# A change to a kernel

A Trainium2 kernel in raw Bass. Each change is traced through the code before it is run; then its result is given, and at the end why.

## The inputs

From the reference program:

~~~python
D_MODEL = 1024
BATCH = 1
SEQ = 128
DEPTH = 2
DEC_BATCH = 1
DEC_SEQ = 256
PAST_LEN = 128
GRID_W = 64
N_EVEN = (DEPTH + 1) // 2
N_ODD = DEPTH // 2
H_RET = 4
RET_DK = 128
RET_DV = 128
RET_W = H_RET * RET_DV
RET_CHUNK = 128
H_DIFF = 4
DIFF_QK = 64
DIFF_V = 128
DIFF_W = H_DIFF * DIFF_V
Q_BLOCK = 128
ROPE_BASE = 10000.0
HY_BANDS = 16
HY_EMB = 1 + 2 * HY_BANDS
HY_FH = 64
HY_DECAY_TARGET = 1e-2
HY_FAST = 0.3
HY_SLOW = 1.5
HY_SHIFT = 0.05
N_EXPERTS = 16
N_GROUPS = 4
TOP_K = 2
D_FF_EXPERT = 512
ALPHA = (2 * DEPTH) ** 0.25
BETA = (8 * DEPTH) ** -0.25
LN_EPS = 1e-5
kernel_name = 'hybrid_retention_diffattn_hyena_moe_diffusion_step'
~~~

The reference program's inputs, by name, type and shape:

~~~text
x_prompt: float32 [1, 128, 1024]
x_sample: float32 [1, 256, 1024]
cache_diff_k: float32 [1, 1, 128, 4, 128]
cache_diff_v: float32 [1, 1, 128, 4, 128]
state_ret_fwd: float32 [1, 1, 4, 128, 128]
state_ret_bwd: float32 [1, 1, 4, 128, 128]
c: float32 [1, 1024]
c_ctx: float32 [1024]
ada_w: float32 [2, 1024, 6144]
ada_b: float32 [2, 6144]
ln_w: float32 [2, 2, 1024]
ln_b: float32 [2, 2, 1024]
ev_w_in: float32 [1, 1024, 3584]
ev_w_out: float32 [1, 1024, 1024]
ret_decay_fwd: float32 [1, 4]
ret_decay_bwd: float32 [1, 4]
ret_gn_w: float32 [1, 512]
diff_lambda: float32 [1, 4, 64]
diff_subln_w: float32 [1, 128]
hy_w_in: float32 [1, 1024, 3072]
hy_conv_w: float32 [1, 3, 3072]
hy_conv_b: float32 [1, 3072]
hy_ffn_w1: float32 [1, 33, 64]
hy_ffn_b1: float32 [1, 64]
hy_ffn_w2: float32 [1, 64, 64]
hy_ffn_b2: float32 [1, 64]
hy_ffn_w3: float32 [1, 64, 2048]
hy_freq: float32 [1, 64]
hy_filter_bias: float32 [1, 1024]
hy_w_out: float32 [1, 1024, 1024]
router_w: float32 [1024, 16]
router_bias: float32 [16]
moe_w_gate: float32 [2, 16, 1024, 512]
moe_w_up: float32 [2, 16, 1024, 512]
moe_w_down: float32 [2, 16, 512, 1024]
~~~

## The kernel

This version passes the check below. Parts that the changes do not touch are left out, as marked.

~~~python
import math
from contextlib import ExitStack
import concourse.bass as bass
from concourse import mybir
import numpy as np
F32 = mybir.dt.float32
I32 = mybir.dt.int32
ACT = mybir.ActivationFunctionType
ALU = mybir.AluOpType
AX = mybir.AxisListType.X
P = 128
D = 1024
KT = D // P
NT = 3
T = NT * P
CTX = P
H = 4
EV_CHUNKS = 7
NE = 16
NG = 4
FT = 4
BLK = 64
HALF = 256
MAX_BLOCKS = NE + 2 * T // BLK
HY_T = 24
FH = 64
EMB = 33
ALPHA = 4 ** 0.25
EPS = 1e-5
LAM_INIT = 0.8 - 0.6 * math.exp(0.0)
QK_SCALE = 64 ** -0.5
BIG = 1e30
ROUND = 1.5 * 2.0 ** 23
TWO_PI_HI = 6.28125
TWO_PI_LO = 2 * math.pi - 6.28125
RING = 6
CHUNK = 4096
STAGING = RING - 1
ADA_ORDER = [(0, 0), (0, 1), (0, 3), (0, 2), (0, 4), (0, 5), (1, 0), (1, 1), (1, 2), (1, 3), (1, 4), (1, 5)]
COLUMN_PAIRS = [p for p in ADA_ORDER if p[1] not in (2, 5)]
GATE_PAIRS = [p for p in ADA_ORDER if p[1] in (2, 5)]
def pair_chunks(layer, q):
    return [("ada", layer, 2 * q), ("ada", layer, 2 * q + 1)]
def matrix_chunks(name, first, last):
    return [(name, 0, c) for c in range(first, last)]
BEFORE = (pair_chunks(0, 0) + pair_chunks(0, 1) + matrix_chunks("ev_in", 0, 3) + pair_chunks(0, 3) + matrix_chunks("ev_in", 3, 7)
          + pair_chunks(0, 2) + pair_chunks(0, 4) + matrix_chunks("ev_out", 0, 2) + pair_chunks(0, 5))
BETWEEN = (pair_chunks(1, 0) + pair_chunks(1, 1) + pair_chunks(1, 2) + pair_chunks(1, 3) + matrix_chunks("hy_in", 0, 6)
# ... lines 49 to 52 left out
CHUNKS = MOE1 + 3 * NE
def ring_slots():
    slots = [i % STAGING for i in range(len(BEFORE))] + [i % RING for i in range(3 * NE)]
    slots += [i % STAGING for i in range(len(BETWEEN))] + [i % RING for i in range(3 * NE)]
    seen = [0] * RING
    held, full, before = [None] * RING, [], []
    for n, slot in enumerate(slots):
        seen[slot] += 1
        full.append(16 * seen[slot])
        before.append(held[slot])
        held[slot] = n
    return slots, full, before
SLOT, FULL, PREVIOUS = ring_slots()
K_ID, K_TRI, K_ONE, K_KEYG, K_KEYE, K_WF, K_LEFT, K_J = 0, 128, 256, 384, 388, 404, 407, 408
K_N = 409
M_RELF, M_RELB, M_MF, M_MB, M_XI, M_XB, M_RC, M_RS, M_DC, M_DS = (
    0, 128, 256, 384, 512, 640, 768, 1024, 1280, 1408)
M_N = 1536
DFT_N = 1280
def constants():
# ... lines 73 to 94 left out
    for tile in range(2):
        t = np.arange(tile * P, tile * P + P)
        for width, c0, s0 in ((128, M_RC, M_RS), (64, M_DC, M_DS)):
            quarter = width // 4
            inv = (10000.0 ** (-np.arange(quarter, dtype=np.float32) / quarter)).astype(np.float32)
            for a, pos in enumerate((t // 64, t % 64)):
                ang = (pos[:, None].astype(np.float32) * inv[None, :]).astype(np.float64)
                for two in range(2):
# ... lines 103 to 106 left out
    for n, base, tiles in ((n_ctx, 0, 1), (n_smp, 256, 2)):
        for k, trig in enumerate((np.cos, np.sin)):
            for tile in range(tiles):
                width = tiles * P
# ... lines 111 to 125 left out
def trunk_program(nc, a, out):
    ctx = ExitStack()
    with ctx:
        def sb(name, shape, dt=F32):
            return ctx.enter_context(nc.sbuf_tensor(name, shape, dt))
        def sem(name):
            return ctx.enter_context(nc.semaphore(name))
        ring = sb("ring", [P, RING, CHUNK])
        x = sb("x", [P, NT, D])
        hT = sb("hT", [P, KT, T])
        arena = sb("arena", [P, 19456])
        keep = sb("keep", [P, K_N])
        small = sb("small", [P, 1664])
        idx = sb("idx", [P, 2 * NT], I32)
        table = sb("table", [1, NE + 1], I32)
        ada_bias = sb("ada_bias", [P, 512])
        bank = [ctx.enter_context(nc.psum_tensor(f"bank{i}", [P, 512], F32))[:, :] for i in range(8)]
        slots = nc.dram_tensor("slot_rows", [(MAX_BLOCKS + 2) * BLK, D], F32).ap()
        gates = nc.dram_tensor("gate_rows", [2, 2, 2, D], F32).ap()
        def at(off, *dims, rows=P, src=arena):
            n = math.prod(dims)
            v = src[0:rows, off:off + n]
            if len(dims) == 2:
                return v.rearrange("p (a b) -> p a b", b=dims[1])
            if len(dims) == 3:
                return v.rearrange("p (a b c) -> p a b c", b=dims[1], c=dims[2])
            return v
        top = [0]
        def tiny(*dims, rows=P):
            off = top[0]
            top[0] += math.prod(dims)
            return at(off, *dims, rows=rows, src=small)
        ident = keep[:, K_ID:K_ID + P]
        tri = keep[:, K_TRI:K_TRI + P]
        ones = keep[:, K_ONE:K_ONE + P]
        xf = x[:, :, :].rearrange("p t d -> p (t d)")
        hf = hT[:, :, :].rearrange("p k t -> p (k t)")
        router_w = tiny(KT, NE)
        router_b = tiny(NE)
        condT = tiny(KT * 2 + 64)
        modT = tiny(48, 2)
        gn_w = tiny(512)
        lam_in = tiny(4, 64)
        subln = tiny(P)
        decay = tiny(2 * H)
        lg = tiny(2 * H)
        lgt = tiny(4, 2 * H)
        g_chunk = tiny(2 * H)
        zeta = tiny(2, H)
        lam = tiny(4)
        stats = tiny(NT, 12)
        mv = tiny(NT, 2)
        sd = tiny(NT)
        rstd = tiny(NT)
        nmr = tiny(NT)
        hy_cols = tiny(104)
        ffn_cols = tiny(3, rows=FH)
        mod_rows = [ring[:, STAGING, q * 512:(q + 1) * 512] for q in range(6)]
        cond_rows = at(18432, P, rows=16)
        hy_rows = at(18560, P, rows=104)
        proj = at(0, NT, EV_CHUNKS, 512)
        QR, KR, VR, GR, QD, KD, VD = range(EV_CHUNKS)
        mixc = at(12288, M_N)
        qdT = at(10752, H, T)
        kdT = at(12288, H, T)
        ckT = at(13824, H, P)
        cv = at(14336, H, P)
        decay_T = at(14848, H, P)
        xi_f = at(15360, H, P)
        xi_b = at(15872, H, P)
        s0 = at(16384, 2, H, P)
        s1 = at(17408, 2, H, P)
        s_out = at(18432, 2, H, P)
        zeros = at(18432, D, rows=BLK)
        decay_bwd = s1[:, 0]
        qrT = at(0, H, T, src=hf)
        krT = at(1536, H, T, src=hf)
        rope_tmp = at(0, 512, src=xf)
        qxi = at(0, 4, H, P, src=xf)
        kz23 = at(2048, 2, 512, src=xf)
        ck_raw = at(2560, 512, src=xf)
        probs = at(0, 2, 2, 384, src=xf)
        adiff = at(1536, 2, 384, src=xf)
        adT = at(2304, 2, 384, src=xf)
        h_tok = at(0, NT, D)
        slot_in = at(3072, 512)
        slot_inT = at(4096, FT, 2, BLK)
        gu_rows = at(4608, 512)
        silu_g = at(5120, FT, BLK)
        act_T = at(5632, FT, BLK)
        slot_out = at(7168, 512)
        picked = at(8192, NT, 2, D)
        x0T = at(0, KT, T)
        ufT = at(3072, KT, T)
# ... lines 220 to 233 left out
        LN_AT = [(0, 4096), (14336, None), (6144, 10240), (14336, None)]
        R0 = 9000
        def rt(k, *dims):
            return at(R0 + 48 * k, *dims)
# ... lines 238 to 261 left out
        cond_act, condT_mm, condT_rdy = sem("cond_act"), sem("condT_mm"), sem("condT_ready")
        ada_mm, mod_row, modT_mm, modT_rdy = sem("ada_mm"), sem("mod_row"), sem("modT_mm"), sem("modT_ready")
        gate_out = [sem(f"gate_out{n}") for n in range(4)]
        xT_mm, hT_act, hT_dve = sem("xT_mm"), sem("hT_act"), sem("hT_dve")
        lg_rdy, tab_act, tab_dve = sem("lg_ready"), sem("tab_act"), sem("tab_dve")
# ... lines 267 to 282 left out
        MS = [{n: sem(f"{n}_{layer}") for n in (
            "row_in", "rowT_mm", "rowT", "gu_mm", "gu_out", "guT_mm", "silu", "act", "down_mm", "slot_evac",
            "slot_stored")} for layer in range(2)]
        fmm, farg, fsin = sem("filter_mm"), sem("filter_arg"), sem("filter_sin")
        hyc_mm, hyc = sem("hycols_mm"), sem("hycols")
# ... lines 288 to 299 left out
        OUT_DMAS = 4
        def cols(w, c):
            return w[:, c * 512:(c + 1) * 512].rearrange("(k p) n -> p k n", p=P)
        def chunk_of(n):
            return BEFORE[n] if n < MOE0 else BETWEEN[n - HYBRID1]
        def chunk_at(*what):
            return BEFORE.index(what) if what in BEFORE else HYBRID1 + BETWEEN.index(what)
        def chunk_src(n):
            name, layer, c = chunk_of(n)
            return cols(a[{"ada": "ada_w", "ev_in": "ev_w_in", "ev_out": "ev_w_out", "hy_in": "hy_w_in", "hy_out": "hy_w_out"}[name]][layer], c)
        def used(n):
            name, layer, c = chunk_of(n)
            if name == "ada":
                return ada_mm, ADA_ORDER.index((layer, c // 2)) + 1
            if name == "ev_in":
                return proj_mm, NT * (c + 1)
            if name == "hy_in":
                return hy_mm, 4 * (c + 1)
            return mix_mm[0 if name == "ev_out" else 1], NT * (c + 1)
        def full(n):
            return ring_full[SLOT[n]], FULL[n]
        def slot8(n):
            return ring[:, SLOT[n], :].rearrange("p (k n) -> p k n", k=KT)
        def slot4(n):
            return ring[:, SLOT[n], :].rearrange("p (k n) -> p k n", k=FT)
        def expert_matrix(sp, layer, e, s, j):
            src = a[("moe_w_gate", "moe_w_up", "moe_w_down")[j]][layer].rearrange("e d f -> (e d) f")
            rows = D if j < 2 else 512
            src = src[bass.ds(e * rows, rows), :].rearrange("(k p) n -> p k n", p=P)
            dst = slot8(s + j) if j < 2 else slot4(s + j)
            sp.dma_start(dst, src).then_inc(ring_full[SLOT[s + j]], 16)
        block = ctx.enter_context(nc.Block())
        def counter(eng, name, value):
            reg = eng.alloc_register(name)
            eng.reg_mov(reg, value)
            return reg
        def wait_counted(eng, semaphore, reg, step):
            eng.wait_ge(semaphore, reg)
            eng.reg_add(reg, reg, step)
        def ln_rows(pool, n):
            off = LN_AT[n][0]
            l, s = n // 2, n % 2
            g = at(off, 2, D)
            pool.wait_ge(gate_out[n], 32)
            for group in range(2):
                pool.dma_start(g[:, group, :], gates[l, s, group:group + 1, :].to_broadcast([P, D])).then_inc(lnrow_in, 16)
            pool.dma_start(at(off + 2 * D, D), a["ln_w"][l, s:s + 1, :].to_broadcast([P, D])).then_inc(lnrow_in, 16)
            pool.dma_start(at(off + 3 * D, D), a["ln_b"][l, s:s + 1, :].to_broadcast([P, D])).then_inc(lnrow_in, 16)
        def ln_sum(n, t):
            r = LN_AT[n][1]
            return picked[:, t, 0, :] if r is None else at(r + t * D, D)
        def pool_ln(pool, n):
            b = at(LN_AT[n][0] + 3 * D, D)
            pool.wait_ge(ln_w, n + 1)
            pool.tensor_tensor(x[:, 0, :], ln_sum(n, 0), b, ALU.add).then_inc(x_rdy, 1)
        def pool_gates(pool, n):
            l, q = GATE_PAIRS[n]
            pool.wait_ge(mod_row, ADA_ORDER.index((l, q)) + 1)
            for odd in range(2):
                pool.dma_start(gates[l, n % 2, :, odd * 512:odd * 512 + 512],
                               mod_rows[q][odd * 64:odd * 64 + 2, :]).then_inc(gate_out[n], 16)
        def pool_moe(pool, l):
            S = MS[l]
            pool.wait_ge(idx_rdy, 2 * (l + 1))
            pool.wait_ge(htok_act, 6 * (l + 1))
            if l == 0:
                pool.wait_ge(zeroed, 16 * ZERO_DMAS)
            for r in range(2):
                for t in range(NT):
                    pool.indirect_dma_start(slots[:, :], bass.IndirectOffsetOnAxis(ap=idx[:, r * NT + t:r * NT + t + 1], axis=0),
                                            h_tok[:, t, :], None).then_inc(scattered, 16)
            pool.wait_ge(table_rdy, l + 1)
            blocks = pool.value_load(table[0:1, NE:NE + 1], min_val=NE, max_val=MAX_BLOCKS)
            pool.wait_ge(scattered, 16 * 6 * (l + 1))
            def row_halves(block):
                for half in range(2):
                    pool.dma_start(slot_in[half * BLK:(half + 1) * BLK, :],
                                   slots[bass.ds(block * BLK, BLK), half * 512:half * 512 + 512]).then_inc(S["row_in"], 16)
            row_halves(0)
            if l == 1:
                pool_gates(pool, 3)
                ln_rows(pool, 3)
            with pool.Fori(1, blocks + 1) as b:
                pool.wait_ge(S["rowT_mm"], b)
                row_halves(b)
            pool.wait_ge(S["row_in"], blocks * 32 + 32)
            pool.wait_ge(S["slot_stored"], blocks * 32 + 32)
            pool.wait_ge(S["rowT"], blocks + 1)
            pool.tensor_tensor(idle, wsel[:, 0, 0:1], wsel[:, 0, 0:1], ALU.add).then_inc(idle_set, 1)
            pool.wait_ge(idle_set, l + 1)
            for t in range(NT):
                for r in range(2):
                    pool.indirect_dma_start(picked[:, t, r, :], None, slots[:, :],
                                            bass.IndirectOffsetOnAxis(ap=idx[:, r * NT + t:r * NT + t + 1], axis=0)).then_inc(gathered[t], 16)
        def hy_half_loads(pool, half):
            for k in range(2):
                pool.dma_start(w3[half][:, k, :], a["hy_ffn_w3"][0][:, k * D + half * 512:k * D + half * 512 + 512]).then_inc(taps_in[half], 16)
            pool.dma_start(win[half], a["c_win"][:, half * 512:half * 512 + 512].rearrange("(t p) n -> p t n", p=P)).then_inc(taps_in[half], 16)
        ROPED = (QR, KR, QD, KD)
        def act_proj_count(c):
            return sum(1 if k in ROPED else NT for k in range(c + 1))
        def dve_proj_count(c):
            return sum(2 if k in ROPED else 0 for k in range(c + 1))
        def act_ada(act, l, q, b):
            act.wait_ge(ada_mm, ADA_ORDER.index((l, q)) + 1)
            act.activation(mod_rows[q], b, ACT.Copy).then_inc(mod_row, 1)
        def pe_condition(pe):
            pe.wait_ge(cond_act, 1)
            pe.transpose(bank[7][:, 0:16], cond_rows, ident[0:16, 0:16]).then_inc(condT_mm, 1)
            pe.wait_ge(condT_rdy, 1)
        def pe_ada(pe, l, q, b):
            chunks = [chunk_at("ada", l, 2 * q + odd) for odd in range(2)]
            for n in chunks:
                pe.wait_ge(*full(n))
            for k in range(KT):
                for odd, n in enumerate(chunks):
                    pe.matmul(b[64 * odd:64 * odd + 64, :], condT[:, 2 * k:2 * k + 64], slot8(n)[:, k, :],
                              start=k == 0, stop=False)
            for odd in range(2):
                i = 12 * l + 2 * q + odd
                last = pe.matmul(b[64 * odd:64 * odd + 64, :], ident[:, i:i + 1].to_broadcast([P, 64]), ada_bias[:, :], start=False, stop=True)
            last.then_inc(ada_mm, 1)
        def pe_ada_columns(pe, l, q, b):
            pe.wait_ge(mod_row, ADA_ORDER.index((l, q)) + 1)
            for j in range(4):
                last = pe.transpose(b[:, j * P:(j + 1) * P], mod_rows[q][:, j * P:(j + 1) * P], ident)
            last.then_inc(modT_mm, 1)
        def dve_ada_columns(dve, l, q, b):
            dve.wait_ge(modT_mm, COLUMN_PAIRS.index((l, q)) + 1)
            src = b.rearrange("p (j o s) -> p o j s", j=4, o=2)[:, :, :, 0:2]
            dst = modT[:, 8 * q:8 * q + 8, :].rearrange("p (o j) g -> p o j g", o=2)
            if q in (0, 3):
                dve.tensor_copy(dst, src).then_inc(modT_rdy, 1)
            else:
                dve.tensor_scalar(dst, src, 1.0, None, ALU.add).then_inc(modT_rdy, 1)
        def pe_modulate(pe, m):
            for k in range(KT):
                if k >= 4:
                    pe.wait_ge(hT_dve if k % 2 else hT_act, 4 * m + (k - 4) // 2 + 1)
                for t in range(NT):
                    if k == 0 and m > 0:
                        pe.wait_ge(x_rdy, NT * (m - 1) + t + 1)
                    last = pe.transpose(bank[3 + k % 4][:, t * P:(t + 1) * P], x[:, t, k * P:(k + 1) * P], ident)
                last.then_inc(xT_mm, 1)
        def pe_projections(pe):
            pe.wait_ge(hT_act, 4)
            pe.wait_ge(hT_dve, 4)
            for c in range(EV_CHUNKS):
                n = chunk_at("ev_in", 0, c)
                pe.wait_ge(*full(n))
                if c >= 2:
                    pe.wait_ge(proj_act, act_proj_count(c - 2))
                    pe.wait_ge(proj_dve, dve_proj_count(c - 2))
                for t in range(NT):
                    for k in range(KT):
                        last = pe.matmul(bank[3 * (c % 2) + t], hT[:, k, t * P:(t + 1) * P], slot8(n)[:, k, :],
                                         start=k == 0, stop=k == KT - 1)
                    last.then_inc(proj_mm, 1)
                if c == 2:
                    pe_ada(pe, 0, 3, bank[6])
                if c == 3:
                    pe_ada_columns(pe, 0, 3, bank[6])
        QKT = [(QR, qrT), (KR, krT), (QD, qdT), (KD, kdT)]
        def pe_mixer(pe):
            pe.wait_ge(proj_act, act_proj_count(6))
            pe.wait_ge(proj_dve, dve_proj_count(6))
            for u in range(16):
# ... lines 467 to 469 left out
                for t in range(NT):
                    last = pe.transpose(bank[u % 8][:, t * P:(t + 1) * P], proj[:, t, c, (u % 4) * P:(u % 4 + 1) * P], ident)
                last.then_inc(qkT_mm, 1)
            pe.wait_ge(ck_in, 16)
            pe.wait_ge(qkT_act, 5)
            for h in range(H):
                last = pe.transpose(bank[0][:, h * P:(h + 1) * P], ck_raw[:, h * P:(h + 1) * P], ident)
            last.then_inc(qkT_mm, 1)
            pe.wait_ge(qkT_act, 9)
            pe.wait_ge(qkT_dve, 8)
            for t in range(NT):
                for h in range(H):
                    last = pe.matmul(bank[t][:, h * P:(h + 1) * P], krT[:, h, t * P:(t + 1) * P], qrT[:, h, t * P:(t + 1) * P],
                                     start=True, stop=True)
                last.then_inc(rsc_mm, 1)
            for s, (kz, t) in enumerate(KZ):
                pe.wait_ge(kz_dve, s + 1)
                for h in range(H):
                    last = pe.matmul(bank[3 + s][:, h * P:(h + 1) * P], kz[:, h * P:(h + 1) * P], proj[:, t, VR, h * P:(h + 1) * P],
                                     start=True, stop=True)
                last.then_inc(kv_mm, 1)
            pe.wait_ge(rsc_dve, 5)
            pe.wait_ge(kv_dve, 2)
            pe.wait_ge(mix_in, 16 * MIX_DMAS)
            for t in range(NT):
                b = bank[(7, 5, 6)[t]]
                for h in range(H):
                    o = b[:, h * P:(h + 1) * P]
                    pe_last = t == 0
                    last = pe.matmul(o, proj[:, t, QD, h * P:(h + 1) * P], proj[:, t, VR, h * P:(h + 1) * P], start=True, stop=pe_last)
                    if t:
                        fwd, bwd = (s0[:, 0], s1[:, 1]) if t == 1 else (s1[:, 0], s0[:, 1])
                        pe.matmul(o, qxi[:, 2 * (t - 1), h, :], fwd[:, h, :], start=False, stop=False)
                        last = pe.matmul(o, qxi[:, 2 * (t - 1) + 1, h, :], bwd[:, h, :], start=False, stop=True)
                last.then_inc(ret_mm, 1)
            pe.wait_ge(kv_act, 2)
            def scores(u):
# ... lines 507 to 509 left out
                for r in range(2):
                    q = qdT[64 * r:64 * r + 64, h, t * P:(t + 1) * P]
                    b = bank[2 * (u % 2) + r]
                    if t == 0:
                        last = pe.matmul(b[:, 0:P], q, kdT[64 * r:64 * r + 64, h, 0:P], start=True, stop=True)
                    else:
                        pe.matmul(b[:, 0:2 * P], q, kdT[64 * r:64 * r + 64, h, P:T], start=True, stop=True)
                        last = pe.matmul(b[:, 2 * P:3 * P], q, ckT[64 * r:64 * r + 64, h, :], start=True, stop=True)
                last.then_inc(dsc_mm, 1)
            def to_keys(u):
                t = u // H
                pe.wait_ge(dcomb, u + 1)
                if u >= 1:
                    pe.wait_ge(daT, u)
                for j in range(1 if t == 0 else 3):
                    last = pe.transpose(bank[4][:, j * P:(j + 1) * P], adiff[:, u % 2, j * P:(j + 1) * P], ident)
                last.then_inc(daT_mm, 1)
            def values(u):
                t, h = divmod(u, H)
                pe.wait_ge(daT, u + 1)
                vs = [proj[:, 0, VD]] if t == 0 else [proj[:, 1, VD], proj[:, 2, VD], cv.rearrange("p h e -> p (h e)")]
                for j, v in enumerate(vs):
                    last = pe.matmul(bank[5 + t][:, h * P:(h + 1) * P], adT[:, u % 2, j * P:(j + 1) * P], v[:, h * P:(h + 1) * P],
                                     start=j == 0, stop=j == len(vs) - 1)
                last.then_inc(dpv_mm, 1)
            scores(0)
            scores(1)
            pe_ada(pe, 0, 2, bank[4])
            pe.wait_ge(mod_row, ADA_ORDER.index((0, 2)) + 1)
            for u in range(12):
                if u < 10:
# ... lines 541 to 549 left out
            for k in range(KT):
                if k == 4:
                    pe.wait_ge(mod_row, ADA_ORDER.index((0, 4)) + 1)
                for t in range(NT):
                    src = proj[:, t, QR if k < 4 else QD, (k % 4) * P:(k % 4 + 1) * P]
                    last = pe.transpose(bank[k][:, t * P:(t + 1) * P], src, ident)
                last.then_inc(cT_mm, 1)
            pe.wait_ge(cT_act, 4)
# ... lines 558 to 562 left out
        def pe_output(pe, n0, src, done):
            for half in range(2):
                pe.wait_ge(*full(n0 + half))
                for t in range(NT):
                    for k in range(KT):
                        last = pe.matmul(bank[2 * t + half], src[:, k, t * P:(t + 1) * P], slot8(n0 + half)[:, k, :],
                                         start=k == 0, stop=k == KT - 1)
                    last.then_inc(done, 1)
        def pe_moe(pe, l, first):
            S = MS[l]
# ... lines 573 to 581 left out
            for u in range(6):
                t, half = divmod(u, 2)
                for j in range(4):
                    last = pe.transpose(bank[u][:, j * P:(j + 1) * P], hT[:, 4 * half + j, t * P:(t + 1) * P], ident)
                last.then_inc(htok_mm, 1)
            pe.wait_ge(mask_rdy, l + 1)
# ... lines 588 to 594 left out
            if l == 1:
                pe_ada(pe, 1, 5, bank[5])
                pe.wait_ge(mod_row, len(ADA_ORDER))
            pe.wait_ge(table_rdy, l + 1)
            def rows_to_channels():
                wait_counted(pe, S["row_in"], rows_due, 32)
                for j in range(FT):
                    last = pe.transpose(bank[0][:, j * P:(j + 1) * P], slot_in[:, j * P:(j + 1) * P], ident)
                last.then_inc(S["rowT_mm"], 1)
            def gate_and_up(s, half, k):
                for side, w in enumerate((slot8(s), slot8(s + 1))):
                    last = pe.matmul(bank[1 + half][side * BLK:(side + 1) * BLK, 0:HALF], slot_inT[:, k % 4, k // 4, :],
                                     w[:, k, half * HALF:(half + 1) * HALF], start=k == 0, stop=k == KT - 1)
                return last
            def features(b, half):
                pe.wait_ge(S["gu_out"], b * 2 + (half + 1))
                for f in (2 * half, 2 * half + 1):
                    last = pe.transpose(bank[3 + half][:, f % 2 * P:(f % 2 + 1) * P], gu_rows[:, f * P:(f + 1) * P], ident)
                last.then_inc(S["guT_mm"], 1)
            def down(s, f):
                for half in range(2):
                    last = pe.matmul(bank[5][half * BLK:(half + 1) * BLK, :], act_T[:, f, :],
                                     slot4(s + 2)[:, f, half * 512:half * 512 + 512], start=f == 0, stop=f == FT - 1)
                return last
# ... lines 619 to 651 left out
        def pe_hyena(pe):
            pe.wait_ge(hT_act, 4 * 3)
            pe.wait_ge(hT_dve, 4 * 3)
            for c in range(HY_T):
# ... lines 656 to 659 left out
                if c == 2:
                    pe.wait_ge(dft_in, 16 * 4)
                    pe.matmul(bank[7][0:FH, 0:T], w1, feat, start=True, stop=True).then_inc(fmm, 1)
                if c == 5:
                    pe.wait_ge(fsin, 1)
                    pe.matmul(bank[7][0:FH, 0:T], w2, sinT, start=True, stop=True).then_inc(fmm, 1)
                for k in range(KT):
                    last = pe.matmul(bank[c % 3][:, 0:T], slot8(n)[:, k, (c % 4) * P:(c % 4 + 1) * P], hT[:, k, :],
# ... lines 668 to 671 left out
            def taps(u):
                pe.wait_ge(taps_in[u // NT], 16 * 3)
                for semaphore, value in tap_banks_read[u]:
                    pe.wait_ge(semaphore, value)
                for r in range(2):
                    last = pe.matmul(bank[tap_bank(u) + r], sinT[:, u % NT * P:(u % NT + 1) * P], w3[u // NT][:, r, :],
                                     start=True, stop=True)
                last.then_inc(tap_mm, 1)
            tap_banks_read = [[], [], [(tap_dve, 1)], [(us_dve, 2)], [(us_dve, 3), (inv_dve, 4)], [(tap_dve, 4)]]
            def input_to_tokens(half):
                if half:
                    pe.wait_ge(ut_act, NT)
                for t in range(NT):
                    for j in range(4):
                        last = pe.transpose(bank[4 + t][:, j * P:(j + 1) * P], ufT[:, 4 * half + j, t * P:(t + 1) * P], ident)
                    last.then_inc(ut_mm, 1)
# ... lines 688 to 736 left out
        def tap_bank(u):
            return 2 * (u % 2)
        def us_bank(m):
            return 2 * (m % 2)
        def inv_bank(u):
            return 0 if u % 2 else 7
        last_dft = [None]
        def pe_dft(pe, o, src, m, comp):
            if m == 0:
                last_dft[0] = pe.matmul(o, dft[:, comp * P:(comp + 1) * P], src[:, 0, :], start=True, stop=True)
                return
            for t in range(2):
                off = 256 + (comp * 2 + t) * 256 + (m - 1) * P
                last_dft[0] = pe.matmul(o, dft[:, off:off + P], src[:, 1 + t, :], start=t == 0, stop=t == 1)
        KZ = [(proj[:, 1, KD, :], 0), (proj[:, 2, KD, :], 0), (kz23[:, 0, :], 1), (kz23[:, 1, :], 2)]
        MIX_DMAS = 3
        ZERO_STEP = 6
        ZERO_DMAS = (MAX_BLOCKS + 2) // ZERO_STEP
        CONST_ALL = 16 * 6
        def chain(eng, s, count):
            def link(ins):
                count[0] += 1
                ins.then_inc(s, 1)
                eng.wait_ge(s, count[0])
            return link
        def filter_sine(act, i):
            act.wait_ge(farg, i + 1)
            act.activation(sinT, arg, ACT.Sin).then_inc(fsin, 1)
        def hy_dst(c):
            return x0T[:, c, :] if c < 8 else ufT[:, c - 8, :] if c < 16 else vT[:, c % 2, :]
        def mod_cols(m):
            sh = 24 * (m % 2)
            return (lambda k, g: modT[:, sh + 8 + k, g:g + 1]), (lambda k, g: modT[:, sh + k, g:g + 1])
        def act_modulate(act, m):
            scale, shift = mod_cols(m)
            act.wait_ge(modT_rdy, 2 * (m + 1))
            for k in range(0, KT, 2):
                act.wait_ge(xT_mm, KT * m + k + 1)
                for g, ts in enumerate((slice(0, P), slice(P, T))):
                    last = act.activation(hT[:, k, ts], bank[3 + k % 4][:, ts], ACT.Identity, bias=shift(k, g), scale=scale(k, g))
                last.then_inc(hT_act, 1)
        def dve_modulate(dve, m):
            scale, shift = mod_cols(m)
            dve.wait_ge(modT_rdy, 2 * (m + 1))
            for k in range(1, KT, 2):
                dve.wait_ge(xT_mm, KT * m + k + 1)
                for g, ts in enumerate((slice(0, P), slice(P, T))):
                    last = dve.tensor_scalar(hT[:, k, ts], bank[3 + k % 4][:, ts], scale(k, g), shift(k, g), ALU.mult, ALU.add)
                last.then_inc(hT_dve, 1)
        def act_ln(act, n):
            if n == 1:
                act_ada(act, 1, 0, bank[0])
            if n % 2:
                for t in range(NT):
                    if n == 1 and t == 2:
                        act_ada(act, 1, 1, bank[1])
                    act.wait_ge(gathered[t], 32 * (n // 2 + 1))
                    act.activation(ln_sum(n, t), ln_sum(n, t), ACT.Copy, scale=wsel[:, 0, t:t + 1]).then_inc(ln_first, 1)
            for t in range(NT):
                act.wait_ge(ln_var, NT * n + t + 1)
# ... lines 797 to 809 left out
            def gated_half(t, half):
                hs = slice(half * 512, half * 512 + 512)
                return dve.tensor_tensor(ln_sum(n, t)[:, hs], bank[2 * t + half], g[:, 0 if t == 0 else 1, hs], ALU.mult)
# ... lines 813 to 840 left out
            def centre(t):
                dve.wait_ge(ln_var, NT * n + t + 1)
                link(dve.scalar_tensor_tensor(ln_sum(n, t), ln_sum(n, t), mv[:, t, 0:1], w, ALU.subtract, ALU.mult))
            def rescale(t):
                dve.wait_ge(ln_sd, NT * n + t + 1)
                link(dve.reciprocal(rstd[:, t:t + 1], sd[:, t:t + 1]))
                dve.wait_ge(x_rdy, NT * n + t)
                dve.scalar_tensor_tensor(x[:, t, :], ln_sum(n, t), rstd[:, t:t + 1], b, ALU.mult, ALU.add).then_inc(x_rdy, 1)
# ... lines 849 to 855 left out
        def act_moe(act, l):
            S = MS[l]
            act.wait_ge(rlog_mm, l + 1)
            act.activation(score.rearrange("p t e -> p (t e)"), bank[7][:, 0:NT * NE], ACT.Sigmoid).then_inc(rscore, 1)
            for u in range(6):
                act.wait_ge(htok_mm, 6 * l + u + 1)
                act.activation(h_tok[:, u // 2, (u % 2) * 512:(u % 2) * 512 + 512], bank[u], ACT.Copy).then_inc(htok_act, 1)
            if l == 1:
                act_ada(act, 1, 5, bank[5])
# ... lines 865 to 868 left out
            with act.Fori(0, blocks) as b:
                for half in range(2):
                    act.wait_ge(S["gu_mm"], b * 2 + (half + 1))
                    act.activation(gu_rows[:, half * HALF:(half + 1) * HALF], bank[1 + half][:, 0:HALF], ACT.Copy).then_inc(S["gu_out"], 1)
                    act.wait_ge(S["guT_mm"], b * 2 + (half + 1))
                    act.activation(silu_g[:, 2 * half:2 * half + 2, :],
# ... lines 875 to 877 left out
                act.wait_ge(S["slot_stored"], b * 32 + 32)
                act.activation(slot_out, bank[5], ACT.Copy).then_inc(S["slot_evac"], 1)
                act.wait_ge(S["slot_evac"], b + 2)
                for half in range(2):
# ... lines 882 to 884 left out
        def dve_moe(dve, link, l):
            S = MS[l]
            dve.wait_ge(rscore, l + 1)
            dve.wait_ge(router_in, 32)
            link(dve.tensor_tensor(sel, score, router_b.rearrange("p (o e) -> p o e", o=1).to_broadcast([P, NT, NE]), ALU.add))
            s4 = sel.rearrange("p t (g q) -> p (t g) q", q=4)
            dve.tensor_tensor(hi2, s4[:, :, 0:4:2], s4[:, :, 1:4:2], ALU.max)
# ... lines 892 to 897 left out
            def first_max(o, src, key, n):
                link(dve.tensor_reduce(rmx, src, AX, ALU.max))
                mb = rmx.rearrange("p (t o) -> p t o", o=1).to_broadcast([P, NT, n])
                link(dve.tensor_tensor(o, src, mb, ALU.is_equal))
                link(dve.tensor_tensor(o, o, key.rearrange("p (o e) -> p o e", o=1).to_broadcast([P, NT, n]), ALU.mult))
                link(dve.tensor_reduce(rmx, o, AX, ALU.max))
                link(dve.tensor_tensor(o, o, mb, ALU.is_equal))
# ... lines 905 to 908 left out
            link(dve.tensor_tensor(selm.rearrange("p t (g q) -> p (t g) q", q=4), s4,
                                   pen.rearrange("p (g o) -> p g o", o=1).to_broadcast([P, NT * NG, 4]), ALU.add))
            key = keep[:, K_KEYE:K_KEYE + NE]
            first_max(oh0, selm, key, NE)
            link(dve.scalar_tensor_tensor(selm, oh0, -BIG, selm, ALU.mult, ALU.add))
            first_max(oh1, selm, key, NE)
            dve.tensor_tensor(mask, oh0, oh1, ALU.add).then_inc(mask_rdy, 1)
            for r, oh in enumerate((oh0, oh1)):
                link(dve.tensor_tensor(eq, oh, score, ALU.mult))
                link(dve.tensor_reduce(wsel[:, r, :], eq, AX, ALU.add))
# ... lines 919 to 934 left out
            dve.tensor_copy(table[0:1, :], base[0:1, :]).then_inc(table_rdy, 1)
            b3 = base[:, 0:NE].rearrange("p (o e) -> p o e", o=1).to_broadcast([P, NT, NE])
            pos = bank[6][:, 0:NT * NE].rearrange("p (t e) -> p t e", e=NE)
            link(dve.scalar_tensor_tensor(soff, b3, float(BLK), pos, ALU.mult, ALU.add))
            for r, oh in enumerate((oh0, oh1)):
                link(dve.tensor_tensor(eq, oh, soff, ALU.mult))
                link(dve.tensor_reduce(slot_f[:, r, :], eq, AX, ALU.add))
# ... lines 942 to 945 left out
            def gated(half):
                up = bank[3 + half][:, 0:2 * P].rearrange("p (f s) -> p f s", f=2)[:, :, BLK:2 * BLK]
                return dve.tensor_tensor(act_T[:, 2 * half:2 * half + 2, :], silu_g[:, 2 * half:2 * half + 2, :], up, ALU.mult)
            dve.wait_ge(S["rowT_mm"], 1)
            dve.tensor_copy(flat, bank[0]).then_inc(S["rowT"], 1)
            with dve.Fori(0, blocks) as b:
                dve.wait_ge(S["silu"], b * 2 + 1)
                gated(0).then_inc(S["act"], 1)
                dve.wait_ge(S["rowT_mm"], b + 2)
                dve.wait_ge(S["gu_mm"], b * 2 + 2)
                dve.tensor_copy(flat, bank[0]).then_inc(S["rowT"], 1)
                dve.wait_ge(S["silu"], b * 2 + 2)
                gated(1).then_inc(S["act"], 1)
        @block.sync
        def _(sp):
            for dst, src in ((cond_rows[0:8, :], a["c_ctx"].rearrange("(k p) -> k p", p=P)),
                             (cond_rows[8:16, :], a["c"][0].rearrange("(k p) -> k p", p=P)), (keep[:, :], a["c_keep"])):
                sp.dma_start(dst, src).then_inc(first_in, 16)
            sp.wait_ge(bias_zero, 1)
            sp.dma_start(ada_bias[0:24, :], a["ada_b"].rearrange("l (c n) -> (l c) n", n=512)).then_inc(first_in, 16)
            def load(n):
                before = PREVIOUS[n]
                if before is not None and MOE0 <= before < HYBRID1:
                    expert_through(0, (before - MOE0) // 3, (before - MOE0) % 3)
                elif before is not None:
                    sp.wait_ge(*used(before))
                sp.dma_start(slot8(n), chunk_src(n)).then_inc(ring_full[SLOT[n]], 16)
            def expert_through(layer, e, j):
                ends = sp.value_load(table[0:1, bass.ds(e + 1, 1)], min_val=1, max_val=MAX_BLOCKS)
                if j < 2:
                    sp.wait_ge(MS[layer]["gu_mm"], ends * 2)
                else:
                    sp.wait_ge(MS[layer]["down_mm"], ends)
            def load_moe(layer, first):
                for e in range(2):
                    for j in range(3):
                        n = first + 3 * e + j
                        if SLOT[n] == STAGING:
                            sp.wait_ge(modT_mm, 4 * (layer + 1))
                            sp.wait_ge(gate_out[2 * layer], 32)
                            sp.wait_ge(gate_out[2 * layer + 1], 32)
                        else:
                            sp.wait_ge(*used(PREVIOUS[n]))
                        expert_matrix(sp, layer, e, first + 3 * e, j)
                sp.wait_ge(table_rdy, layer + 1)
                with sp.Fori(1, NE // 2) as pair:
                    for e in range(2):
                        for j in range(3):
                            if j != 1:
                                expert_through(layer, pair * 2 + (e - 2), j)
                            expert_matrix(sp, layer, pair * 2 + e, first + 3 * e, j)
            for n in range(MOE0):
                load(n)
            load_moe(0, MOE0)
            for n in range(HYBRID1, MOE1):
                load(n)
            load_moe(1, MOE1)
            for t in range(NT):
                sp.wait_ge(x_rdy, 3 * NT + t + 1)
                sp.dma_start(out[0][0] if t == 0 else out[1][0, (t - 1) * P:t * P, :], x[:, t, :]).then_inc(x_out, 16)
            sp.wait_ge(x_out, 16 * NT)
            sp.wait_ge(out_done, 16 * OUT_DMAS)
        @block.gpsimd
        def gpsimd_program(pool):
            pool.dma_start(mixc, a["c_mix"]).then_inc(mixc_in, 16)
            pool.dma_start(router_w, a["router_w"].rearrange("(k p) e -> p k e", p=P)).then_inc(router_in, 16)
            pool.dma_start(router_b, a["router_bias"].rearrange("(o e) -> o e", o=1).to_broadcast([P, NE])).then_inc(router_in, 16)
            pool.dma_start(s0[:, 0], a["state_ret_fwd"][0, 0].rearrange("h d e -> d h e")).then_inc(mix_in, 16)
            pool.dma_start(s0[:, 1], a["state_ret_bwd"][0, 0].rearrange("h d e -> d h e")).then_inc(mix_in, 16)
            pool.dma_start(cv, a["cache_diff_v"][0, 0]).then_inc(mix_in, 16)
            pool.wait_ge(hyc_mm, 1)
            pool.memset(zeros, 0.0).then_inc(zero_rdy, 1)
            pool.wait_ge(zero_rdy, 1)
            rows = slots.rearrange("(b r) n -> r b n", r=BLK)
            for b in range(0, MAX_BLOCKS + 2, ZERO_STEP):
                pool.dma_start(rows[:, b:b + ZERO_STEP, :],
                               zeros.rearrange("p (o n) -> p o n", o=1).to_broadcast([BLK, ZERO_STEP, D])).then_inc(zeroed, 16)
            pool.wait_ge(xT_mm, KT)
            pool.dma_start(ck_raw, a["cache_diff_k"][0, 0].rearrange("t h d -> t (h d)")).then_inc(ck_in, 16)
# ... lines 1025 to 1060 left out
        def tensor_program(pe):
# ... lines 1062 to 1067 left out
            pe.wait_ge(hy_in_s, 16 * 5)
            pe.transpose(bank[7][:, 128:232], hy_rows, ident[0:104, 0:104]).then_inc(hyc_mm, 1)
            pe.wait_ge(x_in, 32)
            pe_modulate(pe, 0)
# ... lines 1072 to 1089 left out
        def scalar_program(act):
            link = chain(act, act_chain, [0])
            one_dma = [
                (decay[:, 0:H], a["ret_decay_fwd"].to_broadcast([P, H])),
                (decay[:, H:2 * H], a["ret_decay_bwd"].to_broadcast([P, H])),
                (lam_in.rearrange("p a b -> p (a b)"), a["diff_lambda"].rearrange("o a b -> o (a b)").to_broadcast([P, 256])),
                (subln, a["diff_subln_w"].to_broadcast([P, P])),
                (gn_w, a["ret_gn_w"].to_broadcast([P, 512])),
            ]
            act.wait_ge(first_in, 16 * 4)
            act.activation(cond_rows, cond_rows, ACT.Silu).then_inc(cond_act, 1)
            act.dma_start(x[:, 0, :], a["x_prompt"][0]).then_inc(x_in, 16)
            act.dma_start(x[:, 1:3, :], a["x_sample"][0].rearrange("(t p) d -> p t d", p=P)).then_inc(x_in, 16)
            for dst, src in one_dma:
                act.dma_start(dst, src).then_inc(const_in, 16)
            act.dma_start(hy_rows[0:72, :], a["hy_conv_w"][0].rearrange("w (c p) -> (w c) p", p=P)).then_inc(hy_in_s, 16)
            act.dma_start(hy_rows[72:96, :], a["hy_conv_b"][0].rearrange("(c p) -> c p", p=P)).then_inc(hy_in_s, 16)
            act.dma_start(hy_rows[96:104, :], a["hy_filter_bias"][0].rearrange("(c p) -> c p", p=P)).then_inc(hy_in_s, 16)
            for j, name in enumerate(("hy_freq", "hy_ffn_b1", "hy_ffn_b2")):
                act.dma_start(ffn_cols[:, j:j + 1], a[name][0].rearrange("(p o) -> p o", o=1)).then_inc(const_in if j == 0 else hy_in_s, 16)
            act_ada(act, 0, 0, bank[0])
# ... lines 1111 to 1127 left out
            for c in range(EV_CHUNKS):
                for t in range(1 if c in ROPED else NT):
                    act.wait_ge(proj_mm, NT * c + t + 1)
                    act.activation(proj[:, t, c, :], bank[3 * (c % 2) + t], ACT.Silu if c == GR else ACT.Copy).then_inc(proj_act, 1)
                if c == 2:
                    act_ada(act, 0, 3, bank[6])
            for u in range(0, 17, 2):
                act.wait_ge(qkT_mm, u + 1)
                if u < 16:
                    act.activation(QKT[u // 4][1][:, u % 4, :], bank[u % 8][:, 0:T], ACT.Copy).then_inc(qkT_act, 1)
                else:
                    act.activation(ckT.rearrange("p h t -> p (h t)"), bank[0], ACT.Copy).then_inc(qkT_act, 1)
            for s in range(2):
                act.wait_ge(kv_mm, s + 1)
                act.wait_ge(zeroed, 16 * ZERO_DMAS)
                act.activation(s_out[:, s].rearrange("p h e -> p (h e)"), bank[3 + s], ACT.Copy).then_inc(kv_act, 1)
            for t in range(NT):
                act.wait_ge(ret_var, t + 1)
                act.activation(hsd_[:, t, :], hmv[:, t, :, 1], ACT.Sqrt, bias=eps_col, scale=1.0).then_inc(ret_sd, 1)
            def exps(u):
                t = u // H
                n = P if t == 0 else 3 * P
                act.wait_ge(dmax, u + 1)
                if u >= 2:
                    act.wait_ge(dcomb, u - 1)
                for r in range(2):
                    last = act.activation(probs[:, u % 2, r, 0:n], bank[2 * (u % 2) + r][:, 0:n], ACT.Exp,
                                          bias=nmx[:, u, r:r + 1], scale=QK_SCALE, accum_out=ssum[:, u, r:r + 1])
                last.then_inc(dexp, 1)
# ... lines 1157 to 1160 left out
            for u in range(12):
# ... lines 1162 to 1164 left out
                n = P if u < H else 3 * P
                act.activation(adT[:, u % 2, 0:n], bank[4][:, 0:n], ACT.Copy).then_inc(daT, 1)
                if u < 10:
                    exps(u + 2)
# ... lines 1169 to 1172 left out
            for k in range(0, KT, 2):
                act.wait_ge(cT_mm, k + 1)
                act.activation(hT[:, k, :], bank[k][:, 0:T], ACT.Copy).then_inc(cT_act, 1)
            act_ln(act, 0)
            act_modulate(act, 1)
# ... lines 1178 to 1192 left out
            for half in range(2):
                for t in range(NT):
                    act.wait_ge(ut_mm, NT * half + t + 1)
                    act.activation(u_tok[:, t, :], bank[4 + t], ACT.Copy).then_inc(ut_act, 1)
                if half:
                    act_ada(act, 1, 4, bank[6])
                for m in range(NT):
                    for comp in range(2):
                        act.wait_ge(sp_mm, 2 * (NT * half + m) + comp + 1)
                        act.activation(spec[:, comp, m, :], bank[2 + comp], ACT.Copy, scale=keep[:, K_WF + m:K_WF + m + 1]).then_inc(sp_act, 1)
            act_ln(act, 2)
            act_modulate(act, 3)
# ... lines 1205 to 1207 left out
        def vector_program(dve):
            link = chain(dve, dve_chain, [0])
            dve.memset(ada_bias[:, :], 0.0).then_inc(bias_zero, 1)
            dve.memset(eps_col, EPS)
            dve.memset(condT[:, 2 * KT:], 0.0)
# ... lines 1213 to 1246 left out
            for c in ROPED:
# ... lines 1248 to 1251 left out
                for t in (1, 2):
# ... lines 1253 to 1262 left out
                    link(last)
                    dve.tensor_tensor(dst, dst, rope_tmp, ALU.add).then_inc(proj_dve, 1)
                    dve.wait_ge(proj_dve, dve_proj_count(c) - 2 + t)
            for u in range(1, 16, 2):
# ... lines 1267 to 1269 left out
            for s, (kz, t) in enumerate(KZ):
                dve.tensor_tensor(kz.rearrange("p (h d) -> p h d", h=H), proj[:, t, KR, :].rearrange("p (h d) -> p h d", h=H),
                                  zeta[:, s % 2, :].rearrange("p (h o) -> p h o", o=1).to_broadcast([P, H, P]), ALU.mult).then_inc(kz_dve, 1)
            dve.wait_ge(qkT_act, 8)
            for t in (1, 2):
# ... lines 1275 to 1304 left out
            def row_max(u):
                n = P if u < H else 3 * P
                dve.wait_ge(dsc_mm, u + 1)
                for r in range(2):
                    last = dve.tensor_reduce(mx[:, u, r:r + 1], bank[2 * (u % 2) + r][:, 0:n], AX, ALU.max)
                link(last)
                dve.tensor_scalar(nmx[:, u, :], mx[:, u, :], -QK_SCALE, None, ALU.mult).then_inc(dmax, 1)
            def combine(u):
                n = P if u < H else 3 * P
                dve.wait_ge(dexp, u + 1)
                link(dve.reciprocal(rsum[:, u, :], ssum[:, u, :]))
                link(dve.tensor_scalar(rsum[:, u, 1:2], rsum[:, u, 1:2], lam[:, 0:1], None, ALU.mult))
                if u >= 2:
                    dve.wait_ge(daT_mm, u - 1)
                link(dve.tensor_scalar(adiff[:, u % 2, 0:n], probs[:, u % 2, 1, 0:n], rsum[:, u, 1:2], None, ALU.mult))
                dve.scalar_tensor_tensor(adiff[:, u % 2, 0:n], probs[:, u % 2, 0, 0:n], rsum[:, u, 0:1], adiff[:, u % 2, 0:n],
                                         ALU.mult, ALU.add).then_inc(dcomb, 1)
# ... lines 1322 to 1357 left out
            def filter_argument(i):
                dve.wait_ge(fmm, i + 1)
                if i:
                    dve.wait_ge(fsin, 1)
                link(dve.tensor_scalar(arg, bank[7][0:FH, 0:T], ffn_cols[:, 1 + i:2 + i], ffn_cols[:, 0:1], ALU.add, ALU.mult))
                link(dve.tensor_scalar(turns, arg, 1 / (2 * math.pi), ROUND, ALU.mult, ALU.add))
                link(dve.tensor_scalar(turns, turns, ROUND, None, ALU.subtract))
                link(dve.scalar_tensor_tensor(arg, turns, -TWO_PI_HI, arg, ALU.mult, ALU.add))
                link(dve.scalar_tensor_tensor(arg, turns, -TWO_PI_LO, arg, ALU.mult, ALU.add))
                dve.tensor_scalar(arg, arg, 3.1415925, -3.1415925, ALU.min, ALU.max).then_inc(farg, 1)
# ... lines 1368 to 1430 left out
_INS = ['x_prompt', 'x_sample', 'cache_diff_k', 'cache_diff_v', 'state_ret_fwd', 'state_ret_bwd', 'c', 'c_ctx',
# ... lines 1432 to 1435 left out
_OUTS = [(1, 128, 1024), (1, 256, 1024), (1, 1, 128, 4, 128), (1, 1, 128, 4, 128), (1, 1, 4, 128, 128), (1, 1, 4, 128, 128)]
def kernel(**inputs):
# ... lines 1438 to 1441 left out
    for name, value in [(n, inputs[n]) for n in _INS] + list(constants().items()):
        v = np.ascontiguousarray(value)
        arrays[f"in_{name}_dram"] = v
        args[name] = nc.dram_tensor(f"in_{name}_dram", v.shape, mybir.dt.from_np(v.dtype), kind="ExternalInput").ap()
    outs = [nc.dram_tensor(f"out_{i}_dram", shape, F32, kind="ExternalOutput").ap() for i, shape in enumerate(_OUTS)]
# ... lines 1447 to 1450 left out
~~~

## The check

Each version is built for the chip and then run in the instruction-level simulator with its race detector on. The run must end, and the outputs must be finite and agree with the reference within bounds. A version can fail by a data race, a semaphore race, a deadlock, NaN or inf, wrong values, a read of memory that it has not written, or a refusal by the build. The simulator fills memory that was never written with NaN and refuses most reads of bytes that still belong to an earlier tile.

## Change 1, to the kernel above

~~~diff
--- before.py
+++ after.py
@@ -162,7 +162,7 @@
         hf = hT[:, :, :].rearrange("p k t -> p (k t)")
         router_w = tiny(KT, NE)
         router_b = tiny(NE)
-        condT = tiny(KT * 2 + 64)
+        condT = tiny(KT * 2 + 32)
         modT = tiny(48, 2)
         gn_w = tiny(512)
         lam_in = tiny(4, 64)
@@ -180,7 +180,7 @@
         nmr = tiny(NT)
         hy_cols = tiny(104)
         ffn_cols = tiny(3, rows=FH)
-        mod_rows = [ring[:, STAGING, q * 512:(q + 1) * 512] for q in range(6)]
+        mod_rows = [ring[:, STAGING, q * HALF:(q + 1) * HALF] for q in range(6)]
         cond_rows = at(18432, P, rows=16)
         hy_rows = at(18560, P, rows=104)
         proj = at(0, NT, EV_CHUNKS, 512)
@@ -340,7 +340,7 @@
             off = LN_AT[n][0]
             l, s = n // 2, n % 2
             g = at(off, 2, D)
-            pool.wait_ge(gate_out[n], 32)
+            pool.wait_ge(gate_out[n], 64)
             for group in range(2):
                 pool.dma_start(g[:, group, :], gates[l, s, group:group + 1, :].to_broadcast([P, D])).then_inc(lnrow_in, 16)
             pool.dma_start(at(off + 2 * D, D), a["ln_w"][l, s:s + 1, :].to_broadcast([P, D])).then_inc(lnrow_in, 16)
@@ -355,9 +355,9 @@
         def pool_gates(pool, n):
             l, q = GATE_PAIRS[n]
             pool.wait_ge(mod_row, ADA_ORDER.index((l, q)) + 1)
-            for odd in range(2):
-                pool.dma_start(gates[l, n % 2, :, odd * 512:odd * 512 + 512],
-                               mod_rows[q][odd * 64:odd * 64 + 2, :]).then_inc(gate_out[n], 16)
+            for j in range(4):
+                pool.dma_start(gates[l, n % 2, :, j * HALF:j * HALF + HALF],
+                               mod_rows[q][j * 32:j * 32 + 2, :]).then_inc(gate_out[n], 16)
         def pool_moe(pool, l):
             S = MS[l]
             pool.wait_ge(idx_rdy, 2 * (l + 1))
@@ -402,7 +402,7 @@
             return sum(2 if k in ROPED else 0 for k in range(c + 1))
         def act_ada(act, l, q, b):
             act.wait_ge(ada_mm, ADA_ORDER.index((l, q)) + 1)
-            act.activation(mod_rows[q], b, ACT.Copy).then_inc(mod_row, 1)
+            act.activation(mod_rows[q], b[:, 0:HALF], ACT.Copy).then_inc(mod_row, 1)
         def pe_condition(pe):
             pe.wait_ge(cond_act, 1)
             pe.transpose(bank[7][:, 0:16], cond_rows, ident[0:16, 0:16]).then_inc(condT_mm, 1)
@@ -412,22 +412,23 @@
             for n in chunks:
                 pe.wait_ge(*full(n))
             for k in range(KT):
-                for odd, n in enumerate(chunks):
-                    pe.matmul(b[64 * odd:64 * odd + 64, :], condT[:, 2 * k:2 * k + 64], slot8(n)[:, k, :],
+                for j in range(4):
+                    pe.matmul(b[32 * j:32 * j + 32, 0:HALF], condT[:, 2 * k:2 * k + 32], slot8(chunks[j // 2])[:, k, j % 2 * HALF:j % 2 * HALF + HALF],
                               start=k == 0, stop=False)
-            for odd in range(2):
-                i = 12 * l + 2 * q + odd
-                last = pe.matmul(b[64 * odd:64 * odd + 64, :], ident[:, i:i + 1].to_broadcast([P, 64]), ada_bias[:, :], start=False, stop=True)
+            for j in range(4):
+                i = 12 * l + 2 * q + j // 2
+                last = pe.matmul(b[32 * j:32 * j + 32, 0:HALF], ident[:, i:i + 1].to_broadcast([P, 32]),
+                                 ada_bias[:, j % 2 * HALF:j % 2 * HALF + HALF], start=False, stop=True)
             last.then_inc(ada_mm, 1)
         def pe_ada_columns(pe, l, q, b):
             pe.wait_ge(mod_row, ADA_ORDER.index((l, q)) + 1)
-            for j in range(4):
+            for j in range(2):
                 last = pe.transpose(b[:, j * P:(j + 1) * P], mod_rows[q][:, j * P:(j + 1) * P], ident)
             last.then_inc(modT_mm, 1)
         def dve_ada_columns(dve, l, q, b):
             dve.wait_ge(modT_mm, COLUMN_PAIRS.index((l, q)) + 1)
-            src = b.rearrange("p (j o s) -> p o j s", j=4, o=2)[:, :, :, 0:2]
-            dst = modT[:, 8 * q:8 * q + 8, :].rearrange("p (o j) g -> p o j g", o=2)
+            src = b[:, 0:2 * P].rearrange("p (j o s) -> p o j s", j=2, o=4)[:, :, :, 0:2]
+            dst = modT[:, 8 * q:8 * q + 8, :].rearrange("p (o j) g -> p o j g", o=4)
             if q in (0, 3):
                 dve.tensor_copy(dst, src).then_inc(modT_rdy, 1)
             else:
@@ -982,8 +983,8 @@
                         n = first + 3 * e + j
                         if SLOT[n] == STAGING:
                             sp.wait_ge(modT_mm, 4 * (layer + 1))
-                            sp.wait_ge(gate_out[2 * layer], 32)
-                            sp.wait_ge(gate_out[2 * layer + 1], 32)
+                            sp.wait_ge(gate_out[2 * layer], 64)
+                            sp.wait_ge(gate_out[2 * layer + 1], 64)
                         else:
                             sp.wait_ge(*used(PREVIOUS[n]))
                         expert_matrix(sp, layer, e, first + 3 * e, j)
~~~

### Trace

1. Hunks in order.
   - `condT` shrinks from 80 to 48 columns in `small`.
   - `mod_rows[q]` becomes ring slot 5, columns 256q to 256q+255.
   - `ln_rows` waits for 64 on `gate_out[n]`.
   - `pool_gates` issues four DMAs, each of 2 rows by 256 columns, from partitions 32j.
   - `act_ada` copies `b[:, 0:HALF]`.
   - `pe_ada` uses four 32-partition outputs of 256 columns, in both the weight and the bias matmuls.
   - `pe_ada_columns` does two transposes.
   - `dve_ada_columns` uses a new view with j=2, o=4.
   - `load_moe` waits for 64 on two `gate_out` semaphores.

2. `condT`. The widest read is `condT[:, 2 * k:2 * k + 32]` at k=7, columns 14 to 45, inside 48. At k=0 it is 0 to 31, at k=3 it is 6 to 37. Who fills the tail? `dve.memset(condT[:, 2 * KT:], 0.0)` is open-ended, so it covers 16 to 47. The evacuation into columns 0 to 15 is in left-out lines and its 16-column source `bank[7][:, 0:16]` is unchanged. Later `tiny` tiles move down by 32 floats, so `small` needs less than before. No byte is read beyond what is filled.

3. What do the 32 stationary columns produce? Column 0 is group 0 for tile k and column 1 is group 1. Columns 2 to 31 are other tiles' conditions or zeros: finite values in rows nobody selects. Output row 32j+s, s in 0 and 1, is therefore the modulation for group s.

4. Which features land at j? `slot8(chunks[j // 2])[:, k, j % 2 * HALF:j % 2 * HALF + HALF]`.
   - j=0: chunk 0, columns 0 to 255, features 0 to 255.
   - j=1: chunk 0, columns 256 to 511.
   - j=2: chunk 1, columns 0 to 255, features 512 to 767.
   - j=3: chunk 1, columns 256 to 511, features 768 to 1023.
   
   In general the features start at 256j. Python precedence makes `j % 2 * HALF` equal (j % 2)*256.

5. Bias. `i = 12 * l + 2 * q + j // 2` picks the ada_b row of the same chunk; l=1, q=5, j=3 gives 23, the last of the 24 loaded rows. The moving slice uses the same `j % 2` half. `ident[:, i:i+1]` broadcast to 32 columns adds that row to all 32 outputs. The other 104 rows of `ada_bias` are memset to 0. The sum agrees with step 4.

6. Do four open accumulation groups in one bank clear each other? All have `start=k == 0` and stay open over k. The outputs are partitions 0-31, 32-63, 64-95 and 96-127. The Trainium skill's PSUM page states that a first matmul clears the bits of the bank only in the quadrants it writes, and that groups in different quadrants are independent. Each j owns exactly one quadrant, so k=0 of j=3 leaves the sums of j=0 to 2 alone. The bias matmul has `start=False` and adds.

7. Are these operands legal? K is 128, M is 32, N is 256 fp32 = 1024 bytes, within a 2048-byte bank. Start partition 96 is the one value no printed matmul used before. The skill's TensorE page lists 0/32/64/96 as output starts and 32j:32j+32 as the column tile form. All four use the same full row span, so they are column tiles, which may touch one bank together in disjoint partitions. Only the last matmul increments `ada_mm`; the same page says MATMULs complete in program order, so its increment covers the other three.

8. `act_ada` reads all 128 partitions of columns 0 to 255. The four quadrants wrote all of them, so no NaN enters. The destination is [P, 256], the same shape as the source. Columns 256 to 511 of the bank are no longer written by `pe_ada`; does anything read them? The printed readers are `act_ada` and the columns view, checked in step 9.

9. Transposes. j=0 and 1 take `mod_rows[q][:, 0:128]` and `[:, 128:256]`, writing b columns 0 to 255. Element b[p, 128j + 32o + s] is feature 256o + 128j + p for group s, i.e. channel tile 2o + j. The source view `b[:, 0:2 * P]` with j=2, o=4 gives s=32, then 0:2, shape [P,4,2,2]. The destination `(o j)` with o=4 splits 8 tiles as 2o + j, shape [P,4,2,2]. For o=3, j=1 that is tile 7, features 896 to 1023: right. For o=1, j=0 it is tile 2, features 256 to 383: right. The view stays three free dimensions, as before, and all the columns it reads are written.

10. Gates. For j=2: `gates[l, n % 2, :, 512:768]` from rows 64 and 65, features 512 to 767, groups 0 and 1. Four DMAs cover columns 0 to 1023 once each. Each adds 16, so the total is 64. Would a wait of 32 survive somewhere? `ln_rows` and both waits in `load_moe` now say 64. Left-out lines might wait too, but none is printed. The value 64 is final, reached only when all four land; no partial count is accepted.

11. Could `load_moe(1, ...)` now hang? Slot 5 waits for `gate_out[3]`, which `pool_gates(pool, 3)` raises after `row_halves(0)`. It needs `mod_row` 12 from `act_ada(act, 1, 5, bank[5])`, itself behind `pe_ada(pe, 1, 5, bank[5])`. That uses an ada chunk already loaded, not an expert matrix in slot 5. The chain does not loop.

12. Slot 5 reuse. The rows now occupy columns 0 to 1535, inside the former 0 to 3071. The six ranges q=0 (0-255), q=3 (768-1023), q=5 (1280-1535) are disjoint. Ada and trunk chunks use slots 0 to 4. Expert loads into slot 5 wait for `modT_mm` 4 or 8 plus both gate stores; the transposes still increment once per pair, so 4 column pairs per layer match. Layer 1's first write follows `ada_mm` from PE, whose layer 0 down matmuls come earlier in PE order. No new overlap arises.

13. Left out: the remaining call sites, among them those in `scalar_program`, `tensor_program`, `pe_hyena` and `act_ln`. The printed ones pass a whole bank, which the new slicing accepts.

14. Nothing found breaks. The riskiest access is the matmul output at partitions 96 to 127 with four groups open in one bank; the quadrant start and per-quadrant clearing close it. The layout agrees through stores, transposes and views. The forecast is a pass, with residual risk in the builder's handling of column tile 96 and in unseen users of the old layout.

Verdict before the run: it passes the check (chance of passing: 88 in 100).

### Result

The version passed the check. It also gave the right result on a Trainium2 chip.

## Why change 1 passed

A near version failed with a semaphore race:

~~~text
SemaphoreRace: SP (I-106) waits for semaphore $122 gate_out0 >= 32, which can be met by Pool (I-449) (incremented it to 16), Pool (I-450) (incremented it to 32) and also by Pool (I-451) (incremented it to 48), Pool (I-452) (incremented it to 64): on hardware the wait may pass after either.
~~~

From that version to this one:

~~~diff
--- before.py
+++ after.py
@@ -984,6 +984,6 @@
                         if SLOT[n] == STAGING:
                             sp.wait_ge(modT_mm, 4 * (layer + 1))
-                            sp.wait_ge(gate_out[2 * layer], 32)
-                            sp.wait_ge(gate_out[2 * layer + 1], 32)
+                            sp.wait_ge(gate_out[2 * layer], 64)
+                            sp.wait_ge(gate_out[2 * layer + 1], 64)
                         else:
                             sp.wait_ge(*used(PREVIOUS[n]))
~~~

`pool_gates` now sends each gate pair with four DMAs, `for j in range(4)`, each ending in `.then_inc(gate_out[n], 16)`. The count goes 16, 32, 48, 64, so every wait meant as "all stored" must ask for 64. `load_moe` is the easiest place to break: before an expert matrix overwrites ring slot 5, which holds `mod_rows`, it must know that those DMAs have finished reading.

The near version differs only in the two waits of `load_moe`, left at 32. Its message names the first: SP waits for `gate_out0 >= 32`, which I-449 and I-450 can meet, and also I-451 and I-452. Issue order does not settle which DMAs have landed. The Trainium skill's DMA page says completion is not FIFO per issuing engine, and that with DMAs sharing a semaphore one's early engine completions can fill another's count. At 32 SP could overwrite gate rows still being read, likely giving wrong gates; not run on a chip. With 64, the full total, only all four together meet the wait. The rule comes from the message and that page.

The four matmul groups share a bank, but each writes its own quadrant through `b[32 * j:32 * j + 32, 0:HALF]`. The skill's PSUM page says a first matmul clears bits only in the quadrants it writes.

The trace in hindsight. The forecast was right. Step 10 decided it: four DMAs of 16 give 64, and both `load_moe` waits ask for 64; it did not spell out that 32 would be a semaphore race. Step 6 closes the PSUM risk.

Step 7 is false in "Start partition 96 is the one value no printed matmul used before": the printed matmul outputs started at 0 or 64, so 32 is new as well. The legality argument covers both.

Step 12 rested on left-out lines when it put the layer 0 down matmuls before layer 1's first `pe_ada` "in PE order"; those call sites are not printed.

The result settles step 14's doubts about the builder's handling of column tile 96 and unseen users of the old layout, and step 13's unseen call sites, for this check and the chip run.

To carry over. When one transfer is split into more DMAs on the same semaphore, recount the total and check every wait that means "all done", including waits on another engine that guard reuse of the source buffer. When matmul groups in one PSUM bank, each opened with its own `start=True`, are split further, check that each open group keeps its own 32-partition quadrant.
